# Rotary position embedding over eight batches with cosine and sine tables

A Trainium2 kernel in Tile, and a series of changes to it. Each change is traced through the code, then its result is given.

Each of the 8 batches is loaded into one of five SBUF buffers `xts`, 16 rows of 512 values per partition, and is computed in place. An A region takes a sine product on gpsimd into the 18-slot ring `t2` and a cosine product on the vector engine into PSUM `t1`, and the vector engine adds the two. B and C regions sum their two products by matmuls with an identity in PSUM `o`, and the scalar engine copies the sum back; in a C region the vector engine also makes the sine product. The whole body is one critical section ordered by hand-placed semaphores: `landed` for loads, five alternating `pairs` for A products, `read` for ring slots, and `stored` for buffer reuse and the closing waits. Stores go out on the scalar queue, and on the sync queue for the last batch.

## The reference

~~~python
import numpy as np
def setup_inputs():
    batch = 8
    seq_len = 2048
    n_heads = 8
    d_head = 64
    return {
        "x": np.random.randn(batch, seq_len, n_heads, d_head).astype(np.float32),
        "cos": np.random.randn(seq_len, d_head // 2).astype(np.float32),
        "sin": np.random.randn(seq_len, d_head // 2).astype(np.float32),
    }
def reference(x: np.ndarray, cos: np.ndarray, sin: np.ndarray) -> np.ndarray:
    x1 = x[..., : x.shape[-1] // 2]
    x2 = x[..., x.shape[-1] // 2 :]
    cos = cos[None, :, None, :]
    sin = sin[None, :, None, :]
    out1 = x1 * cos - x2 * sin
    out2 = x1 * sin + x2 * cos
    return np.concatenate([out1, out2], axis=-1)
import numpy as _np_drawn
_drawn = setup_inputs
def setup_inputs():
    _np_drawn.random.seed(90595198)
    return _drawn()
~~~

## The kernel

This version passes the check below.

~~~python
import dataclasses
from contextlib import ExitStack
import concourse.bass as bass
import concourse.tile as tile
from concourse import bass_utils, mybir
from concourse._compat import with_exitstack
@with_exitstack
def kernel_body(
    ctx: ExitStack,
    tc: tile.TileContext,
    x: bass.AP,
    cos: bass.AP,
    sin: bass.AP,
    out: bass.AP,
):
    nc = tc.nc
    keep = tc.keep_in_program_order
    f32 = mybir.dt.float32
    PSUM = bass.MemoryType.PSUM
    B, S, H, D = x.shape
    Dh = D // 2
    P = 128
    HD = H * D
    R = S // P
    ROW = R * HD
    UNIT = 4 * HD
    NBUF = 5
    C = 512
    last = B - 1
    xv = x.rearrange("b (q r) h d -> b q (r h d)", q=P)
    ov = out.rearrange("b (q r) h d -> b q (r h d)", q=P)
    cos_src = cos.rearrange("(q r) d -> q r d", q=P)
    sin_src = sin.rearrange("(q r) d -> q r d", q=P)
    pool = ctx.enter_context(tc.tile_pool(name="sb", bufs=1))
    psum = ctx.enter_context(tc.tile_pool(name="ps", bufs=1, space=PSUM))
    def sb(name, shape):
        return pool.tile([P] + shape, f32, tag=name, name=name)
    cos_sb = sb("cos_sb", [R, Dh])
    sin_sb = sb("sin_sb", [R, Dh])
    sgn = sb("sgn", [R, 2, Dh])
    eye = sb("eye", [P])
    neye = sb("neye", [P])
    xts = [sb(f"xt{i}", [ROW]) for i in range(NBUF)]
    RING = 18
    t2 = sb("t2", [RING * HD])
    t1 = psum.tile([P, 5 * HD], f32, tag="t1", name="t1")
    cos_ps = psum.tile([P, R, Dh], f32, tag="cp", name="cos_ps")
    sin_ps = psum.tile([P, R, Dh], f32, tag="sp", name="sin_ps")
    o = psum.tile([P, HD], f32, tag="o", name="o")
    class Count:
        def __init__(self, name):
            self.sem = nc.alloc_semaphore(name)
            self.n = 0
        def by(self, ins, n=1):
            ins.then_inc(self.sem, n)
            self.n += n
            return self, self.n
    def wait(engine, point):
        engine.wait_ge(point[0].sem, point[1])
    crit = tc.tile_critical(no_gpsimd_drain=True)
    crit.__enter__()
    dve, prod, mm, act = (Count(n) for n in ("dve", "prod", "mm", "act"))
    pairs = [Count(f"pair{i}") for i in range(5)]
    landed = {}
    stored = {}
    read = [None] * RING
    known = {}
    def need(engine, *points):
        for count, v in points:
            if v > known.get((engine, count), 0):
                known[(engine, count)] = v
                engine.wait_ge(count.sem, v)
    age = [0] * RING
    tiles = 0
    def place(n, late):
        nonlocal tiles
        at = min(range(RING - n + 1), key=lambda i: max(age[i : i + n]))
        tiles += 1
        age[at : at + n] = [tiles + late] * n
        before = {}
        for p in filter(None, read[at : at + n]):
            before[p[0]] = max(p[1], before.get(p[0], 0))
        return at, list(before.items())
    def load(b):
        parts = [(0, 5), (5, 5), (10, 6)] if b == 0 else [(0, R)]
        if b >= NBUF:
            for point in stored[b - NBUF]:
                wait(nc.sync, point)
        for lo, n in parts:
            cols = slice(lo * HD, (lo + n) * HD)
            ins = nc.sync.dma_start(out=xts[b % NBUF][:, cols], in_=xv[b, :, cols])
            point = Count(f"ld{b}_{lo}").by(ins, 16)
            for r in range(lo, lo + n):
                landed[(b, r)] = point
            if b == 0 and lo == 0:
                cos_in = Count("cos_in").by(nc.sync.dma_start(out=cos_sb, in_=cos_src), 16)
        return cos_in if b == 0 else None
    def store(b, lo, n, needs):
        engine = nc.sync if b == last else nc.scalar
        for point in needs:
            wait(engine, point)
        cols = slice(lo * HD, (lo + n) * HD)
        ins = engine.dma_start(out=ov[b, :, cols], in_=xts[b % NBUF][:, cols])
        stored.setdefault(b, []).append(Count(f"st{b}_{lo}").by(ins, 16))
    sin_in = Count("sin_in").by(nc.scalar.dma_start(out=sin_sb, in_=sin_src), 16)
    cos_in = load(0)
    for b in range(1, NBUF):
        load(b)
    need(nc.gpsimd, prod.by(nc.gpsimd.memset(eye, 0.0)))
    eye_done = prod.by(
        nc.gpsimd.affine_select(
            out=eye,
            in_=eye,
            compare_op=mybir.AluOpType.not_equal,
            fill=1.0,
            base=0,
            pattern=[[-1, P]],
            channel_multiplier=1,
        )
    )
    wait(nc.scalar, sin_in)
    nsin_done = act.by(nc.scalar.mul(sgn[:, :, 0, :], sin_sb, -1.0))
    wait(nc.scalar, cos_in)
    wait(nc.scalar, landed[(0, 0)])
    known[(nc.vector, landed[(0, 0)][0])] = 16
    cos_done = act.by(nc.scalar.copy(cos_ps, cos_sb))
    sgn_done = act.by(nc.scalar.copy(sgn[:, :, 1, :], sin_sb))
    sin_done = act.by(nc.scalar.copy(sin_ps, sin_sb))
    wait(nc.scalar, eye_done)
    neye_done = act.by(nc.scalar.mul(neye, eye, -1.0))
    def repeat(table, n):
        dims = [table.ap[0][:], table.ap[1][:], [0, n]] + [d[:] for d in table.ap[2:]]
        return dataclasses.replace(table, ap=dims)
    def region(b, lo, n):
        return xts[b % NBUF][:, lo * HD : (lo + n) * HD]
    def products(at, n):
        return t2[:, at * HD : (at + n) * HD]
    def sines(b, lo, n, count, late):
        at, before = place(n, late)
        xt = region(b, lo, n)
        need(nc.gpsimd, *before, landed[(b, lo)])
        if (b, lo) == (0, 0):
            xu = xt.rearrange("p (g u d) -> p g u d", u=2, d=Dh)
            tu = products(at, n).rearrange("p (g u d) -> p g u d", u=2, d=Dh)
            for u, tab in ((1, sin_sb), (0, sgn[:, :, 0, :])):
                need(nc.gpsimd, sin_in if u else nsin_done)
                done = count.by(
                    nc.gpsimd.tensor_mul(
                        out=tu[:, :, u, :].rearrange("p (r h) d -> p r h d", h=H),
                        in0=xu[:, :, 1 - u, :].rearrange("p (r h) d -> p r h d", h=H),
                        in1=repeat(tab[:, lo : lo + n, :], H),
                    )
                )
            need(nc.gpsimd, sgn_done)
            return at, done
        x5 = xt.rearrange("p (r h u d) -> p r h u d", r=n, h=H, u=2)
        swapped = dataclasses.replace(
            x5, offset=x5.offset + Dh, ap=[d[:] for d in x5.ap[:3]] + [[-Dh, 2], x5.ap[4][:]]
        )
        out = products(at, n).rearrange("p (r h u d) -> p r h u d", r=n, h=H, u=2)
        ins = nc.gpsimd.tensor_mul(out=out, in0=swapped, in1=repeat(sgn[:, lo : lo + n], H))
        return at, count.by(ins)
    def times(out, table, b, lo, n):
        return nc.vector.tensor_mul(
            out=out.rearrange("p (r k d) -> p r k d", r=n, d=Dh),
            in0=region(b, lo, n).rearrange("p (r k d) -> p r k d", r=n, d=Dh),
            in1=repeat(table[:, lo : lo + n, :], 2 * H),
        )
    t1_read = cos_done
    copied = neye_done
    turn = 0
    def on_vector(b, lo, n):
        nonlocal t1_read, turn
        pair = pairs[turn]
        turn = (turn + 1) % len(pairs)
        at, done = sines(b, lo, n, pair, 0)
        need(nc.vector, landed[(b, lo)], t1_read)
        wait(nc.vector, pair.by(times(t1[:, : n * HD], cos_ps, b, lo, n)))
        t1_read = dve.by(
            nc.vector.tensor_add(out=region(b, lo, n), in0=t1[:, : n * HD], in1=products(at, n))
        )
        read[at : at + n] = [t1_read] * n
        return t1_read
    def on_tensor(b, lo, n, crossed=False):
        nonlocal copied
        if crossed:
            at, before = place(n, n // 2)
            need(nc.vector, landed[(b, lo)], *before, sin_done)
            need(nc.vector, dve.by(times(products(at, n), sin_ps, b, lo, n)))
        else:
            at, made = sines(b, lo, n, prod, n // 2)
            need(nc.vector, made)
            known[(nc.vector, landed[(b, lo)][0])] = 16
        wait(nc.tensor, dve.by(times(region(b, lo, n), cos_ps, b, lo, n)))
        xt, prods = region(b, lo, n), products(at, n)
        if crossed:
            xu, tu = (a.rearrange("p (g u d) -> p g u d", u=2, d=Dh) for a in (xt, prods))
            groups = [slice(j * 2 * H, (j + 1) * 2 * H) for j in range(n // 2)]
            work = [(xu[:, g, u], tu[:, g, 1 - u], eye if u else neye) for g in groups for u in range(2)]
        else:
            cols = [slice(j * HD, (j + 1) * HD) for j in range(n)]
            work = [(xt[:, c], prods[:, c], eye) for c in cols]
        for xj, tj, sign in work:
            wait(nc.tensor, copied)
            nc.tensor.matmul(o, eye, xj, start=True, stop=False)
            summed = mm.by(nc.tensor.matmul(o, sign, tj, start=False, stop=True))
            wait(nc.scalar, summed)
            src = o.rearrange("p (g d) -> p g d", d=Dh) if crossed else o
            copied = act.by(nc.scalar.copy(xj, src))
            read[at : at + n] = [summed] * n
        return copied
    PLANS = (
        "A5 A5 B1 A5",
        "C6 A5 A5",
        "B1 A5 A5 A5",
        "C6 A5 A5",
        "B1 A5 A5 A5",
        "B4 A5 A5 A2",
        "B1 A5 A5 A5",
        "B2 A5 A5 A4",
    )
    FIRST = [(0, 5), (5, 5), (10, 6)]
    LAST = [(0, 7), (7, 5), (12, 4)]
    wait(nc.tensor, eye_done)
    for b in range(B):
        plan, lo = [], 0
        for tile_ in PLANS[b].split():
            plan.append((tile_[0], lo, int(tile_[1])))
            lo += int(tile_[1])
        shares = {0: FIRST, last: LAST}.get(b, [(0, R)])
        done = {}
        for kind, lo, n in plan:
            point = on_vector(b, lo, n) if kind == "A" else on_tensor(b, lo, n, kind == "C")
            for r in range(lo, lo + n):
                done[r] = point
            while shares and all(r in done for r in range(shares[0][0], sum(shares[0]))):
                s0, sn = shares.pop(0)
                needs = {}
                for r in range(s0, s0 + sn):
                    count, v = done[r]
                    needs[count] = max(v, needs.get(count, 0))
                store(b, s0, sn, needs.items())
        if b + NBUF <= last:
            load(b + NBUF)
    for b in range(last + 1 - NBUF, B):
        for point in stored[b]:
            wait(nc.gpsimd, point)
    crit.__exit__(None, None, None)
_INS = ['x', 'cos', 'sin']
_OUTS = [((8, 2048, 8, 64), 'float32')]
def kernel(**inputs):
    import numpy as _np
    import concourse.bacc as _bacc
    import concourse.tile as _tile
    from concourse import mybir as _mybir
    from concourse.bass_utils import run_bass_kernel_spmd as _run
    nc = _bacc.Bacc("TRN2", target_bir_lowering=False, num_devices=1)
    arrays, args = {}, []
    for name in _INS:
        a = _np.ascontiguousarray(inputs[name])
        if a.dtype.kind in "iu":
            a = a.astype(_np.int64)
        arrays[f"in_{name}_dram"] = a
        args.append(nc.dram_tensor(f"in_{name}_dram", a.shape, _mybir.dt.from_np(a.dtype), kind="ExternalInput").ap())
    for i, (shape, dtype) in enumerate(_OUTS):
        dt = _mybir.dt.from_np(_np.dtype(dtype))
        args.append(nc.dram_tensor(f"out_{i}_dram", shape, dt, kind="ExternalOutput").ap())
    with _tile.TileContext(nc) as tc:
        kernel_body(tc, *args)
    r = _run(nc, [arrays], core_ids=[0])
    got = tuple(r.results[0][f"out_{i}_dram"] for i in range(len(_OUTS)))
    return got[0]
~~~

## The check

Each version is built for the chip and then run in the instruction-level simulator with its race detector on. The run must end, and the outputs must be finite and agree with the reference within bounds. A version can fail by a data race (a PSUM bank conflict among them), a semaphore race, a deadlock, NaN or inf, wrong values, a read of memory that it has not written, or a refusal by the build. The simulator fills memory that was never written with NaN and refuses most reads of bytes that still belong to an earlier tile. Tile gives a tile its slot at its first write; tiles of one tag take their slots in the order in which the code first writes them, while other ready work may be reordered; a deadlock over slots is found when the kernel is built.

## Change 1, to the kernel above

~~~diff
--- before.py
+++ after.py
@@ -82,7 +82,7 @@
             before[p[0]] = max(p[1], before.get(p[0], 0))
         return at, list(before.items())
     def load(b):
-        parts = [(0, 5), (5, 5), (10, 6)] if b == 0 else [(0, R)]
+        parts = [(0, 4), (4, 4), (8, 8)] if b == 0 else [(0, R)]
         if b >= NBUF:
             for point in stored[b - NBUF]:
                 wait(nc.sync, point)
@@ -210,7 +210,7 @@
             read[at : at + n] = [summed] * n
         return copied
     PLANS = (
-        "A5 A5 B1 A5",
+        "A4 A4 A4 A4",
         "C6 A5 A5",
         "B1 A5 A5 A5",
         "C6 A5 A5",
@@ -219,8 +219,9 @@
         "B1 A5 A5 A5",
         "B2 A5 A5 A4",
     )
-    FIRST = [(0, 5), (5, 5), (10, 6)]
+    FIRST = [(0, 4), (4, 4), (8, 4), (12, 4)]
     LAST = [(0, 7), (7, 5), (12, 4)]
+    VSLOT = 1
     wait(nc.tensor, eye_done)
     for b in range(B):
         plan, lo = [], 0
@@ -242,6 +243,12 @@
                 store(b, s0, sn, needs.items())
         if b + NBUF <= last:
             load(b + NBUF)
+    final = stored[last][-1][0].sem
+    for engine, slot in ((nc.vector, VSLOT), (nc.scalar, 0), (nc.gpsimd, 0)):
+        engine.addr_align(128, offset=slot)
+        engine.wait_ge(final, 1)
+        for _ in range(6):
+            engine.nop()
     for b in range(last + 1 - NBUF, B):
         for point in stored[b]:
             wait(nc.gpsimd, point)
~~~

The change cuts batch 0's plan and `FIRST` stores into four-row pieces and its loads into pieces of four, four and eight rows, and adds an aligned `wait_ge(final, 1)` with six nops on the vector, scalar and gpsimd queues before the closing waits. Two things are to be checked: whether a wait for 1 on the last store's semaphore is ordered and legal, and whether each batch 0 region lies inside the load whose `landed` point it awaits.

`stored[last][-1]` is the point of the store of rows 12 to 15 of batch 7, so `final` is the semaphore `st7_12`. That store goes out on `nc.sync`, and `Count(f"st{b}_{lo}").by(ins, 16)` raises the semaphore by 16. The Trainium skill, under "DMA: Bandwidth & Descriptors", says that the 16 is made of single increments from SDMA engines that finish independently, and that only the full 16 means all data has landed. `engine.wait_ge(final, 1)` on `nc.vector`, `nc.scalar` and `nc.gpsimd` can therefore pass part-way through one store's rise from 0 to 16. That is a semaphore race. Only the simulator's rule is broken: nops follow the wait, and gpsimd's closing `wait(nc.gpsimd, point)` still asks for 16, so a chip would not be harmed.

The loads set `landed` for rows 0 to 3, 4 to 7 and 8 to 15. Regions of "A4 A4 A4 A4" start at rows 0, 4, 8 and 12, so two equal a load and two lie inside the third. This place holds, and the version fails on `st7_12`.

Verdict: it fails with a semaphore race.

Result: the version failed with a semaphore race.

~~~text
SemaphoreRace: Activation (I-471) waits for semaphore $133 st7_12 >= 1, which can be met part-way through SP (I-430) (incremented it to 16): on hardware the wait may pass before all of it has landed.
~~~

## Change 2, to the kernel above

~~~diff
--- before.py
+++ after.py
@@ -82,7 +82,7 @@
             before[p[0]] = max(p[1], before.get(p[0], 0))
         return at, list(before.items())
     def load(b):
-        parts = [(0, 5), (5, 5), (10, 6)] if b == 0 else [(0, R)]
+        parts = [(0, 4), (4, 4), (8, 8)] if b == 0 else [(0, R)]
         if b >= NBUF:
             for point in stored[b - NBUF]:
                 wait(nc.sync, point)
@@ -210,7 +210,7 @@
             read[at : at + n] = [summed] * n
         return copied
     PLANS = (
-        "A5 A5 B1 A5",
+        "A4 A4 A4 A4",
         "C6 A5 A5",
         "B1 A5 A5 A5",
         "C6 A5 A5",
@@ -219,8 +219,9 @@
         "B1 A5 A5 A5",
         "B2 A5 A5 A4",
     )
-    FIRST = [(0, 5), (5, 5), (10, 6)]
-    LAST = [(0, 7), (7, 5), (12, 4)]
+    FIRST = [(0, 4), (4, 4), (8, 4), (12, 4)]
+    LAST = [(0, 7), (7, 5), (12, 2), (14, 2)]
+    VSLOT = 1
     wait(nc.tensor, eye_done)
     for b in range(B):
         plan, lo = [], 0
@@ -242,6 +243,12 @@
                 store(b, s0, sn, needs.items())
         if b + NBUF <= last:
             load(b + NBUF)
+    final = stored[last][-1][0].sem
+    for engine, slot in ((nc.vector, VSLOT), (nc.scalar, 0), (nc.gpsimd, 0)):
+        engine.addr_align(128, offset=slot)
+        engine.wait_ge(final, 1)
+        for _ in range(6):
+            engine.nop()
     for b in range(last + 1 - NBUF, B):
         for point in stored[b]:
             wait(nc.gpsimd, point)
~~~

The change re-cuts batch 0 into four-row regions, splits the last store into two of two rows, and adds an aligned `wait_ge(final, 1)` with nops on three engines. Two things are to be checked: whether both two-row stores wait for the region that writes rows 12 to 15, and whether a wait for 1 on `final`, which its store raises by 16, is ordered and legal.

Batch 7 keeps "B2 A5 A5 A4", with regions at rows 0, 2, 7 and 12. The last A4 writes rows 12 to 15 with one `tensor_add`, and `done[r]` receives that one `dve` point for all four rows. Only then does the `while shares` loop pop (12, 2) and (14, 2). Each builds `needs` from its own two rows, and `nc.sync` waits for that same point before each `dma_start`. Both stores are ordered behind the add.

`stored[last][-1]` is now the store of rows 14 and 15, so `final` is `st7_14`, raised by 16 through `.by(ins, 16)`. Under "DMA: Bandwidth & Descriptors" the Trainium skill says that an intermediate value of such a semaphore does not tell which bytes have landed. `engine.wait_ge(final, 1)` asks for exactly such a value, on three engines including `nc.scalar`. The wait can pass while the store is still moving, which is a semaphore race. On a chip nops follow it, and gpsimd's closing loop still waits for 16, so no data would be harmed there.

Verdict: it fails with a semaphore race.

Result: the version failed with a semaphore race.

~~~text
SemaphoreRace: Activation (I-474) waits for semaphore $134 st7_14 >= 1, which can be met part-way through SP (I-432) (incremented it to 16): on hardware the wait may pass before all of it has landed.
~~~

## Change 3, to the kernel above

~~~diff
--- before.py
+++ after.py
@@ -82,7 +82,7 @@
             before[p[0]] = max(p[1], before.get(p[0], 0))
         return at, list(before.items())
     def load(b):
-        parts = [(0, 5), (5, 5), (10, 6)] if b == 0 else [(0, R)]
+        parts = [(0, 4), (4, 4), (8, 8)] if b == 0 else [(0, R)]
         if b >= NBUF:
             for point in stored[b - NBUF]:
                 wait(nc.sync, point)
@@ -210,17 +210,17 @@
             read[at : at + n] = [summed] * n
         return copied
     PLANS = (
-        "A5 A5 B1 A5",
+        "A4 A4 A4 A4",
         "C6 A5 A5",
         "B1 A5 A5 A5",
         "C6 A5 A5",
         "B1 A5 A5 A5",
-        "B4 A5 A5 A2",
+        "B2 A5 A5 A4",
         "B1 A5 A5 A5",
         "B2 A5 A5 A4",
     )
-    FIRST = [(0, 5), (5, 5), (10, 6)]
-    LAST = [(0, 7), (7, 5), (12, 4)]
+    FIRST = [(0, 4), (4, 4), (8, 4), (12, 4)]
+    LAST = [(0, 7), (7, 5), (12, 2), (14, 2)]
     wait(nc.tensor, eye_done)
     for b in range(B):
         plan, lo = [], 0
@@ -242,9 +242,16 @@
                 store(b, s0, sn, needs.items())
         if b + NBUF <= last:
             load(b + NBUF)
-    for b in range(last + 1 - NBUF, B):
-        for point in stored[b]:
-            wait(nc.gpsimd, point)
+    ends = [point for b in range(last + 1 - NBUF, B) for point in stored[b]]
+    done = nc.alloc_semaphore("done")
+    for engine in (nc.vector, nc.scalar, nc.gpsimd):
+        if engine is not nc.vector:
+            engine.addr_align(128, offset=1)
+        wait(engine, ends[-2])
+        for _ in range(2 if engine is nc.vector else 5):
+            engine.sem_inc(done, 1)
+    for point in ends[:-2] + ends[-1:]:
+        wait(nc.gpsimd, point)
     crit.__exit__(None, None, None)
 _INS = ['x', 'cos', 'sin']
 _OUTS = [((8, 2048, 8, 64), 'float32')]
~~~

The change re-cuts batches 0 and 5 and the last store, and makes three engines wait on `ends[-2]` and then increment a new semaphore `done`. Two things are to be checked: whether increments of `done` from three engines, with no wait on it, are free of a semaphore race, and whether gpsimd still waits for every store in `ends` before the critical section closes.

The vector engine runs `engine.sem_inc(done, 1)` twice, and scalar and gpsimd run it five times each, so the new semaphore receives 12 increments. Its only uses are `nc.alloc_semaphore("done")` and those increments. For these engine increments a semaphore race would need a wait whose threshold can be met by the wrong increments, and no wait names this semaphore. The wait in front, `wait(engine, ends[-2])`, asks for 16 on `st7_12`, the full count of one store. The `needs` of that store hold only the add of batch 7's last A4, which stands earlier on the vector queue, and the earlier waits on `nc.sync` are also for work queued ahead of these waits, so the wait is met.

`ends` runs over batches 3 to 7: `st3_0`, `st4_0`, `st5_0`, `st6_0`, `st7_0`, `st7_7`, `st7_12` and `st7_14`, eight points. Gpsimd waits for `ends[-2]` in the engine loop. The closing loop over `ends[:-2] + ends[-1:]` gives it the other seven, each at 16. Stores of batches 0 to 2 are awaited by `load(b)` for batches 5 to 7. Every store is covered.

The re-cut plans keep their order. The four-row regions of batch 0 lie inside its loads, each `t2` range waits for its `read` points through `before`, and from the fifth A region on the newest add that gpsimd has awaited is two or three A regions back, while a pair returns after five.

Verdict: it passes the check.

Result: the version passed the check.

## Change 4, to the kernel above

~~~diff
--- before.py
+++ after.py
@@ -82,7 +82,7 @@
             before[p[0]] = max(p[1], before.get(p[0], 0))
         return at, list(before.items())
     def load(b):
-        parts = [(0, 5), (5, 5), (10, 6)] if b == 0 else [(0, R)]
+        parts = [(0, 4), (4, 4), (8, 8)] if b == 0 else [(0, R)]
         if b >= NBUF:
             for point in stored[b - NBUF]:
                 wait(nc.sync, point)
@@ -210,17 +210,18 @@
             read[at : at + n] = [summed] * n
         return copied
     PLANS = (
-        "A5 A5 B1 A5",
+        "A4 A4 A4 A4",
         "C6 A5 A5",
         "B1 A5 A5 A5",
         "C6 A5 A5",
         "B1 A5 A5 A5",
-        "B4 A5 A5 A2",
+        "B5 A4 A4 A3",
         "B1 A5 A5 A5",
         "B2 A5 A5 A4",
     )
-    FIRST = [(0, 5), (5, 5), (10, 6)]
-    LAST = [(0, 7), (7, 5), (12, 4)]
+    FIRST = [(0, 4), (4, 4), (8, 4), (12, 4)]
+    LAST = [(0, 7), (7, 5), (12, 2), (14, 2)]
+    VSLOT = 1
     wait(nc.tensor, eye_done)
     for b in range(B):
         plan, lo = [], 0
@@ -242,6 +243,12 @@
                 store(b, s0, sn, needs.items())
         if b + NBUF <= last:
             load(b + NBUF)
+    final = stored[last][-2][0].sem
+    for engine, slot in ((nc.vector, VSLOT), (nc.scalar, 0), (nc.gpsimd, 0)):
+        engine.addr_align(128, offset=slot)
+        engine.wait_ge(final, 16)
+        for _ in range(6):
+            engine.nop()
     for b in range(last + 1 - NBUF, B):
         for point in stored[b]:
             wait(nc.gpsimd, point)
~~~

The change re-cuts batch 0 into four-row regions, gives batch 5 the plan "B5 A4 A4 A3", splits the last store, and adds aligned waits for 16 on the second-to-last store with nops. Two things are to be checked: whether `place` and `pairs` keep gpsimd from reusing `t2` slots or pair counts early, and whether the three engines' waits on `final` are always satisfied.

In batch 5, `place` returns slots 10 to 14 for B5, 0 to 3 and 4 to 7 for the two A4, and 15 to 17 for A3. Their `read` entries are batch 3's C6 and batch 4's first A5 for B5, batch 4's second A5 for the first A4, its second and third A5 for the next, and batch 4's first A5 and the B1 sums of batches 2 and 4 for A3. `need(nc.gpsimd, *before, landed[(b, lo)])` awaits these `dve` and `mm` points before the product is written.

A pair returns after five A regions, and the vector engine passes its `pair` wait before issuing the add that raises `dve`. From the fifth A region on, the newest add that gpsimd has awaited is two or three A regions back. No pair is raised again early.

`stored[last][-2]` is `st7_12`, raised only by its own store, to 16. `nc.sync` issues that store after the add of batch 7's last A4, which precedes `engine.wait_ge(final, 16)` on the vector queue. The scalar and gpsimd waits also follow all their batch work, so each wait is met in full.

Verdict: it passes the check.

Result: the version passed the check.

## Change 5, on top of change 4

~~~diff
--- before.py
+++ after.py
@@ -215,12 +215,12 @@
         "B1 A5 A5 A5",
         "C6 A5 A5",
         "B1 A5 A5 A5",
-        "B5 A4 A4 A3",
+        "B4 A5 A5 A2",
         "B1 A5 A5 A5",
         "B2 A5 A5 A4",
     )
     FIRST = [(0, 4), (4, 4), (8, 4), (12, 4)]
-    LAST = [(0, 7), (7, 5), (12, 2), (14, 2)]
+    LAST = [(0, 7), (7, 5), (12, 4)]
     VSLOT = 1
     wait(nc.tensor, eye_done)
     for b in range(B):
~~~

The change gives batch 5 the plan "B4 A5 A5 A2" and makes rows 12 to 15 of the last batch one store, so `final` becomes the semaphore of `st7_7`. Two things are to be checked: whether gpsimd still awaits the last store after the waits on `final`, and whether the new region sizes keep each reuse of `t2` and `pairs` behind its earlier reader.

With three shares in `LAST`, `stored[last]` holds `st7_0`, `st7_7` and `st7_12`. `final` is `st7_7`, raised by one store to 16, and `engine.wait_ge(final, 16)` asks for all of it. The `needs` of that store hold only the add on rows 7 to 11, which stands earlier on the vector queue, and the earlier waits on `nc.sync` are also for work queued ahead of these waits. Then gpsimd's loop over batches 3 to 7 runs `wait(nc.gpsimd, point)` on every entry, and batch 7's list ends with `st7_12` at 16. The last store is awaited.

"B4 A5 A5 A2" takes `t2` slots 10 to 13, 0 to 4, 5 to 9 and 16 to 17. Batch 6 then takes slot 14, 0 to 4, 5 to 9 and 10 to 14. Its first two A5 await the adds of batch 5's two A5, and its third awaits the `mm` sums of batch 5's B4 and its own B1, all through `before`.

The vector engine passes each `pair` wait before its add. In batches 5 to 7 the newest add gpsimd has awaited is two to four A regions back, while a pair returns after five. Both reuses are ordered.

Verdict: it passes the check.

Result: the version passed the check.

## Change 6, on top of change 3

~~~diff
--- before.py
+++ after.py
@@ -215,7 +215,7 @@
         "B1 A5 A5 A5",
         "C6 A5 A5",
         "B1 A5 A5 A5",
-        "B2 A5 A5 A4",
+        "B4 A5 A5 A2",
         "B1 A5 A5 A5",
         "B2 A5 A5 A4",
     )
~~~

The change sets batch 5's plan to "B4 A5 A5 A2" in place of "B2 A5 A5 A4" and leaves the loads, stores and closing `done` increments alone. Two things are to be checked: whether each `t2` range that `place` returns is overwritten only after its recorded reads, and whether gpsimd's increment of a reused `pairs` semaphore comes only after the vector engine's earlier wait on it.

Before batch 5, slots 0 to 4 and 5 to 9 were last read by batch 4's second and third A5, slot 10 by batch 3's C6, slots 11 to 15 by batch 4's first A5, and slots 16 and 17 by the B1 sums of batches 2 and 4. `place` gives B4 slots 10 to 13, the two A5 slots 0 to 4 and 5 to 9, and A2 slots 16 and 17. `before` holds the largest `dve` or `mm` count for each range, and `need(nc.gpsimd, *before, landed[(b, lo)])` precedes the product. No range is overwritten ahead of its readers.

Batch 5's A regions are the 15th to 17th, and they reuse the pairs of the 10th to 12th. Before writing, gpsimd has awaited the adds of the 13th, 14th and 14th. Each such add was issued after the vector engine passed the older `wait(nc.vector, pair.by(...))`. In batches 6 and 7 the newest awaited add is three or four A regions back, still fewer than five. So gpsimd cannot raise a reused pair while an earlier wait on it is open.

Verdict: it passes the check.

Result: the version passed the check.
